# Feed-forward layers reworked: seven-product 2x2 block multiplication for gate and up, new hidden groups, slot and bank plans, and earlier rotary tables

A Trainium2 kernel in Tile, reviewed for correctness before it was run.

## The reference

~~~python
import math
import jax, jax.numpy as jnp
from jax import lax
import numpy as np
D_MODEL = 1024
BATCH = 1
SEQ = 512
DEPTH = 2
N_A_LAYERS = DEPTH // 2
N_B_LAYERS = DEPTH - N_A_LAYERS
CONV_WIDTH = 31
DIFF_HEADS = 8
DIFF_HEAD_DIM = 64
DIFF_V_DIM = 2 * DIFF_HEAD_DIM
ROT_DIM = DIFF_HEAD_DIM // 4
ROPE_THETA = 500000.0
Q_BLOCK = 128
MEM_TOKENS = 256
MEM_HEADS = 4
MEM_HEAD_DIM = D_MODEL // MEM_HEADS
FFN_HIDDEN = -(-(8 * D_MODEL) // (3 * 256)) * 256
RMS_EPS = 1e-6
LN_EPS = 1e-5
SUBLN_EPS = 1e-5
kernel_name = "yoco_conformer_conv_diff_attn_memory_trunk"
def rms_norm(x, g, eps=RMS_EPS):
    xf = x.astype(jnp.float32)
    y = xf * lax.rsqrt(jnp.mean(xf * xf, axis=-1, keepdims=True) + eps)
    return (y * g.astype(jnp.float32)).astype(x.dtype)
def layer_norm(x, g, b, eps=LN_EPS):
    xf = x.astype(jnp.float32)
    mu = jnp.mean(xf, axis=-1, keepdims=True)
    xc = xf - mu
    y = xc * lax.rsqrt(jnp.mean(xc * xc, axis=-1, keepdims=True) + eps)
    return (y * g.astype(jnp.float32) + b.astype(jnp.float32)).astype(x.dtype)
def rope_tables(positions):
    inv_freq = ROPE_THETA ** (-jnp.arange(0, ROT_DIM, 2, dtype=jnp.float32) / ROT_DIM)
    ang = positions.astype(jnp.float32)[..., None] * inv_freq
    return jnp.cos(ang), jnp.sin(ang)
def apply_partial_rope(t, cos, sin):
    half = ROT_DIM // 2
    tf = t.astype(jnp.float32)
    r1 = tf[..., :half]
    r2 = tf[..., half:ROT_DIM]
    c = cos[:, :, None, None, :]
    s = sin[:, :, None, None, :]
    out = jnp.concatenate([r1 * c - r2 * s, r1 * s + r2 * c, tf[..., ROT_DIM:]], axis=-1)
    return out.astype(t.dtype)
def conformer_conv(h, w_pw1, b_pw1, w_dw, b_dw, ln_g, ln_b, w_pw2, b_pw2):
    u = h @ w_pw1 + b_pw1
    a, gate = jnp.split(u, 2, axis=-1)
    u = a * jax.nn.sigmoid(gate)
    u = lax.conv_general_dilated(
        u, w_dw[:, None, :].astype(u.dtype), window_strides=(1,),
        padding=((CONV_WIDTH - 1, 0),),
        dimension_numbers=("NWC", "WIO", "NWC"),
        feature_group_count=D_MODEL) + b_dw
    u = jax.nn.silu(layer_norm(u, ln_g, ln_b))
    return u @ w_pw2 + b_pw2
def shared_kv(x, kv_norm, w_k, w_v, cos, sin):
    B, S, _ = x.shape
    h = rms_norm(x, kv_norm)
    k = apply_partial_rope((h @ w_k).reshape(B, S, DIFF_HEADS, 2, DIFF_HEAD_DIM), cos, sin)
    v = (h @ w_v).reshape(B, S, DIFF_HEADS, DIFF_V_DIM)
    return k, v
def diff_attention(h, k, v, cos, sin, w_q, lq1, lk1, lq2, lk2, subln_g, w_o, lambda_init):
    B, S, _ = h.shape
    q = apply_partial_rope((h @ w_q).reshape(B, S, DIFF_HEADS, 2, DIFF_HEAD_DIM), cos, sin)
    lam = (jnp.exp(jnp.sum(lq1.astype(jnp.float32) * lk1.astype(jnp.float32)))
           - jnp.exp(jnp.sum(lq2.astype(jnp.float32) * lk2.astype(jnp.float32)))
           + lambda_init)
    n_blocks = S // Q_BLOCK
    q_blocks = q.reshape(B, n_blocks, Q_BLOCK, DIFF_HEADS, 2, DIFF_HEAD_DIM).swapaxes(0, 1)
    k_pos = jnp.arange(S)
    scale = DIFF_HEAD_DIM ** -0.5
    def one_block(args):
        blk, qb = args
        q_pos = blk * Q_BLOCK + jnp.arange(Q_BLOCK)
        s = jnp.einsum('bqhcd,bkhcd->bhcqk', qb, k,
                       preferred_element_type=jnp.float32) * scale
        mask = k_pos[None, :] <= q_pos[:, None]
        p = jax.nn.softmax(jnp.where(mask, s, -jnp.inf), axis=-1)
        a = p[:, :, 0] - lam * p[:, :, 1]
        return jnp.einsum('bhqk,bkhe->bqhe', a.astype(v.dtype), v)
    o = lax.map(one_block, (jnp.arange(n_blocks), q_blocks))
    o = o.swapaxes(0, 1).reshape(B, S, DIFF_HEADS, DIFF_V_DIM)
    o = rms_norm(o, subln_g, SUBLN_EPS) * (1.0 - lambda_init)
    return o.reshape(B, S, DIFF_HEADS * DIFF_V_DIM) @ w_o
def memory_cross_attention(h, mem, w_q, w_k, w_v, w_o):
    B, S, _ = h.shape
    M = mem.shape[1]
    q = (h @ w_q).reshape(B, S, MEM_HEADS, MEM_HEAD_DIM)
    k = (mem @ w_k).reshape(B, M, MEM_HEADS, MEM_HEAD_DIM)
    v = (mem @ w_v).reshape(B, M, MEM_HEADS, MEM_HEAD_DIM)
    s = jnp.einsum('bshd,bmhd->bhsm', q, k, preferred_element_type=jnp.float32) * MEM_HEAD_DIM ** -0.5
    p = jax.nn.softmax(s, axis=-1)
    o = jnp.einsum('bhsm,bmhd->bshd', p.astype(v.dtype), v).reshape(B, S, D_MODEL)
    return o @ w_o
def swiglu(h, w_gate, w_up, w_down):
    return (jax.nn.silu(h @ w_gate) * (h @ w_up)) @ w_down
def setup_inputs(seed: int = 0) -> dict:
    key = jax.random.key(seed)
    ks = iter(jax.random.split(key, 40))
    f32 = jnp.float32
    def w(shape, fan_in):
        return jax.random.normal(next(ks), shape, f32) * (fan_in ** -0.5)
    def gain(shape):
        return 1.0 + 0.02 * jax.random.normal(next(ks), shape, f32)
    def small(shape, scale=0.01):
        return scale * jax.random.normal(next(ks), shape, f32)
    D, F, A, Bn = D_MODEL, FFN_HIDDEN, N_A_LAYERS, N_B_LAYERS
    QK = DIFF_HEADS * 2 * DIFF_HEAD_DIM
    VW = DIFF_HEADS * DIFF_V_DIM
    x = jax.random.normal(next(ks), (BATCH, SEQ, D), f32)
    mem = jax.random.normal(next(ks), (BATCH, MEM_TOKENS, D), f32)
    offset = jax.random.randint(next(ks), (BATCH, 1), 0, 1024, dtype=jnp.int32)
    positions = (offset + jnp.arange(SEQ, dtype=jnp.int32)[None, :]).astype(jnp.int32)
    return {
        "x": x, "mem": mem, "positions": positions,
        "norm_mix": gain((DEPTH, D)), "norm_mem": gain((DEPTH, D)),
        "norm_ffn": gain((DEPTH, D)), "norm_final": gain((D,)),
        "conv_w_pw1": w((A, D, 2 * D), D), "conv_b_pw1": small((A, 2 * D)),
        "conv_w_dw": w((A, CONV_WIDTH, D), CONV_WIDTH), "conv_b_dw": small((A, D)),
        "conv_ln_g": gain((A, D)), "conv_ln_b": small((A, D)),
        "conv_w_pw2": w((A, D, D), D), "conv_b_pw2": small((A, D)),
        "kv_norm": gain((D,)), "w_k_shared": w((D, QK), D), "w_v_shared": w((D, VW), D),
        "diff_w_q": w((Bn, D, QK), D),
        "diff_lambda_q1": small((Bn, DIFF_HEAD_DIM), 0.1), "diff_lambda_k1": small((Bn, DIFF_HEAD_DIM), 0.1),
        "diff_lambda_q2": small((Bn, DIFF_HEAD_DIM), 0.1), "diff_lambda_k2": small((Bn, DIFF_HEAD_DIM), 0.1),
        "diff_subln_g": gain((Bn, DIFF_V_DIM)), "diff_w_o": w((Bn, VW, D), VW),
        "mem_w_q": w((DEPTH, D, D), D), "mem_w_k": w((DEPTH, D, D), D),
        "mem_w_v": w((DEPTH, D, D), D), "mem_w_o": w((DEPTH, D, D), D),
        "ffn_w_gate": w((DEPTH, D, F), D), "ffn_w_up": w((DEPTH, D, F), D),
        "ffn_w_down": w((DEPTH, F, D), F),
    }
def reference(x, mem, positions, norm_mix, norm_mem, norm_ffn, norm_final,
              conv_w_pw1, conv_b_pw1, conv_w_dw, conv_b_dw, conv_ln_g, conv_ln_b,
              conv_w_pw2, conv_b_pw2, kv_norm, w_k_shared, w_v_shared,
              diff_w_q, diff_lambda_q1, diff_lambda_k1, diff_lambda_q2, diff_lambda_k2,
              diff_subln_g, diff_w_o, mem_w_q, mem_w_k, mem_w_v, mem_w_o,
              ffn_w_gate, ffn_w_up, ffn_w_down):
    cos, sin = rope_tables(positions)
    k_sh = None
    v_sh = None
    for i in range(DEPTH):
        if i < N_A_LAYERS:
            a = i
            h = rms_norm(x, norm_mix[i])
            x = x + conformer_conv(h, conv_w_pw1[a], conv_b_pw1[a], conv_w_dw[a], conv_b_dw[a],
                                   conv_ln_g[a], conv_ln_b[a], conv_w_pw2[a], conv_b_pw2[a])
        else:
            b = i - N_A_LAYERS
            if b == 0:
                k_sh, v_sh = shared_kv(x, kv_norm, w_k_shared, w_v_shared, cos, sin)
            lambda_init = 0.8 - 0.6 * math.exp(-0.3 * i)
            h = rms_norm(x, norm_mix[i])
            x = x + diff_attention(h, k_sh, v_sh, cos, sin, diff_w_q[b],
                                   diff_lambda_q1[b], diff_lambda_k1[b],
                                   diff_lambda_q2[b], diff_lambda_k2[b],
                                   diff_subln_g[b], diff_w_o[b], lambda_init)
        x = x + memory_cross_attention(rms_norm(x, norm_mem[i]), mem,
                                       mem_w_q[i], mem_w_k[i], mem_w_v[i], mem_w_o[i])
        x = x + swiglu(rms_norm(x, norm_ffn[i]), ffn_w_gate[i], ffn_w_up[i], ffn_w_down[i])
    return rms_norm(x, norm_final)
_drawn_inputs = setup_inputs
def setup_inputs(seed=0):
    import zlib
    import numpy as np
    out = dict(_drawn_inputs(seed))
    spreads = {}
    factors = {'norm_mix': 3.677,
     'norm_mem': 8.0,
     'norm_ffn': 2.945,
     'norm_final': 7.466,
     'conv_b_pw1': 6.162,
     'conv_b_dw': 2.828,
     'conv_ln_g': 3.051,
     'conv_ln_b': 5.756,
     'conv_b_pw2': 3.124,
     'kv_norm': 4.756,
     'diff_lambda_q1': 5.176,
     'diff_lambda_k1': 7.593,
     'diff_lambda_q2': 3.918,
     'diff_lambda_k2': 6.986,
     'diff_subln_g': 24.281}
    for name, (base, spread) in spreads.items():
        noise = np.random.default_rng([zlib.crc32(name.encode()), seed]).standard_normal(out[name].shape)
        drawn = base * np.exp(spread * noise) if base else spread * noise
        out[name] = __import__('jax').numpy.asarray(drawn.astype(out[name].dtype))
    for name, factor in factors.items():
        out[name] = (out[name] * factor).astype(out[name].dtype)
    return out
~~~

## The kernel before

This version passed the check below.

Parts that the change does not touch are left out, as marked.

~~~python
import itertools
import math
from contextlib import ExitStack
from decimal import Decimal, getcontext
import numpy as np
import concourse.bass as bass
import concourse.tile as tile
from concourse import mybir
from concourse.masks import make_identity
from concourse._compat import with_exitstack
F32 = mybir.dt.float32
F32R = mybir.dt.float32r
BF16 = mybir.dt.bfloat16
I32 = mybir.dt.int32
AF = mybir.ActivationFunctionType
ALU = mybir.AluOpType
AX = mybir.AxisListType
PSUM = bass.MemoryType.PSUM
P = 128
D = 1024
KT = D // P
S = 512
NB = S // P
F = 2816
M = 256
CW = 31
H = 8
RMS_EPS = 1e-6
LN_EPS = 1e-5
SUBLN_EPS = 1e-5
LAMBDA_INIT = 0.8 - 0.6 * math.exp(-0.3)
INV_FREQ = [float(np.float32(500000.0 ** (-2 * i / 16))) for i in range(8)]
FFN_GROUPS = [list(range(0, 8)), list(range(8, 16)), list(range(16, 22))]
NEG = -1.0e30
POOL_TAPS = [1, 2, 3, 4, 5, 6]
PE_TAPS = {6: [0, 8, 10, 12, 14, 16], 7: [0, 8, 10, 12, 14, 16, 18, 20, 22, 24, 26, 28]}
WARM = 30
FILL = [4, 5, 2, 2, 1, 2, 2, 6]
getcontext().prec = 60
_PI = Decimal("3.14159265358979323846264338327950288419716939937510582097494459")
def _pieces(value, bits, count):
    out, rest = [], value
    for _ in range(count):
        e = math.floor(math.log2(abs(float(rest))))
        q = Decimal(2) ** (e - bits + 1)
        piece = (rest / q).to_integral_value() * q
        out.append(float(piece))
        rest -= piece
    return out
PERIODS = [(float(1 / p), _pieces(p, bits, count))
           for p, bits, count in ((2 * _PI * 4096, 7, 8), (2 * _PI, 12, 4))]
ROUND = 12582912.0
GLOBAL = {"R": 2, "rs": 2, "ss": 1, "xg": 16}
NSLOT, NBIG = 34, 23
TABLES = {"CT": [32], "ST": [33]}
MEMB = {"e": 4, "sq": 1, "mo": 16}
FFN0B = {"tg": 3, "sg": 3, "tu": 4, "ta": 4, "sq": 2, "ctab": 2, "stab": "ctab", "lq": 2, "lpr": "lq", **TABLES}
FFNB = {"tg": 3, "sg": 3, "tu": 4, "ta": 4, "sq": 2, "gf": 2, "xo": 8}
CONV = {"mkf": 8, "mq": 1, "tg": 2, "sg": 2, "g": 2, "q": 2, "z": "tg", "dq": 2,
        "lss": 1, "msrc": 2, "mks": "msrc", "sq": "dq", "u": 8}
SLOTS = {
    "c": CONV, "c2": CONV, "m0": {"mkf": 8, **MEMB}, "m1": {"fetch": 4, **MEMB}, "f0": FFN0B, "f1": FFNB,
    "d": {"ks": 4, "at": 6, "kr": 1, "sh": 3, "p": 6, "p1": 2, "of": 2, "q": 8, "sq": "sh", **TABLES},
}
MEMG = {"st": 3, "wh": 3, "wl": 3, "mk": 2, "mv": 3, "mq": 4, "mpT": 3}
FFNG = {"st": 4, "wh": 3, "wl": 3, "a": 11}
BIG = {
    "c": {"memx": 4, "st": 5, "wh": 4, "wl": 4, "up": 2, "dg": 2}, "c2": {"memx": 4, "st": 3, "wh": 3, "wl": 3, "sl": 8},
    "m0": MEMG, "m1": MEMG, "f0": FFNG, "f1": FFNG,
    "d": {"st": 3, "wh": 3, "wl": 3, "qs": 2, "o": 7, "vv": 4},
}
MEMP = {"lin": "01", "ms": "23", "out": "04152637", "": "4567"}
FFNP = {"": "01234567"}
CONVP = {"": "0123", "conv": "45", "piv": "67", "silu": "67", "st": "5", "bc": "4", "out": "012356"}
BANKS = {
    "c": CONVP, "c2": CONVP,
    "m0": MEMP, "m1": MEMP, "f0": FFNP, "f1": FFNP,
    "d": {"": "01", "s": "234", "pT": "56", "st": ("pT",), "po": "7", "out": "01234", "q": "01234"},
}
@with_exitstack
def trunk(ctx, tc, xt, memt, rows, taps, pos, norm_final, conv_w_pw1, conv_w_pw2, w_k_shared, w_v_shared,
          diff_w_q, diff_lambda_q1, diff_lambda_k1, diff_lambda_q2, diff_lambda_k2, diff_w_o,
          mem_w_q, mem_w_k, mem_w_v, mem_w_o, ffn_w_gate, ffn_w_up, ffn_w_down, out):
    nc = tc.nc
    V, A, G = nc.vector, nc.scalar, nc.gpsimd
    constp = ctx.enter_context(tc.tile_pool(name="const", bufs=1))
    glob = ctx.enter_context(tc.tile_pool(name="glob", bufs=1))
    dram = ctx.enter_context(tc.tile_pool(name="dram", bufs=1, space=bass.MemoryType.DRAM))
    psum = ctx.enter_context(tc.tile_pool(name="psum", bufs=1, space=PSUM))
    uid = [0]
    cur = {"pinned": False}
    class Products:
        def matmul(self, *args, **kw):
            ins = nc.tensor.matmul(*args, **kw)
            return tc.keep_in_program_order(ins) if cur["pinned"] else ins
        def transpose(self, *args, **kw):
            ins = nc.tensor.transpose(*args, **kw)
            return tc.keep_in_program_order(ins) if cur["pinned"] else ins
    T = Products()
    def nm(s):
        uid[0] += 1
        return f"{s}{uid[0]}"
    def divide(plan, limit):
        slots, n = {}, 0
        for kind, count in plan.items():
            if isinstance(count, list):
                slots[kind] = [count, 0]
            elif not isinstance(count, str):
                slots[kind] = [list(range(n, n + count)), 0]
                n += count
        taken = [i for kind, count in plan.items() if not isinstance(count, str) for i in slots[kind][0]]
        assert len(set(taken)) == len(taken) and max(taken) < limit, (plan, n)
        for kind, other in plan.items():
            if isinstance(other, str):
                slots[kind] = slots[other]
        return slots
    def phase(name):
        banks = {kind: [ids, 0] for kind, ids in BANKS[name].items() if isinstance(ids, str)}
        banks.update({kind: banks[ids[0]] for kind, ids in BANKS[name].items() if not isinstance(ids, str)})
        if cur.get("plan") is not SLOTS[name]:
            cur.update(plan=SLOTS[name], slots=divide(SLOTS[name], NSLOT))
        cur.update(big=divide(BIG[name], NBIG), banks=banks)
    def turn(ring):
        ring[1] += 1
        return ring[0][(ring[1] - 1) % len(ring[0])]
    def const(name, shape, dtype=F32):
        return constp.tile(list(shape), dtype, name=name)
    def tl(name, shape=(P, 512), dtype=F32):
        if name in GLOBAL:
            return glob.tile(list(shape), dtype, tag=name, name=nm(name), bufs=GLOBAL[name])
        if name in cur["big"]:
            return glob.tile(list(shape), dtype, tag=f"big{turn(cur['big'][name])}", name=nm(name), bufs=1)
        return glob.tile(list(shape), dtype, tag=f"slot{turn(cur['slots'][name])}", name=nm(name), bufs=1)
    def pair(name, shape=(P, 512)):
        if name in cur["big"]:
            t = tl(name, [shape[0], 2, *shape[1:]], F32R)
            return t[:, 0], t[:, 1]
        return tl(name, shape, F32R), tl(name, shape, F32R)
    def small(name, shape, dtype=F32):
        return glob.tile(list(shape), dtype, tag="small", name=nm(name), bufs=24)
    def bank(name, shape=(P, 512)):
        b = turn(cur["banks"].get(name) or cur["banks"][""])
        return psum.tile(list(shape), F32, tag=f"bank{b}", name=nm("ps_" + name), bufs=1)
    def f(ap):
        return ap.bitcast(F32)
    ident = const("ident", [P, P])
    make_identity(nc, ident)
    mhalf = const("mhalf", [P, NB])
    V.memset(mhalf, -0.5)
# ... lines 150 to 157 left out
    identb = const("identb", [P, P], BF16)
    V.tensor_copy(identb, ident)
    prm = const("prm", [P, ROWS])
    xT = [const(f"xT{t}", [P, S]) for t in range(KT)]
    def pc(name, i=0):
        c = COL[name] + i
        return prm[:, c:c + 1]
    def weights(src, lo=None):
        a, c = src.shape[0] // P, src.shape[1]
        st = tl("st", (P, a, c))
        nc.sync.dma_start(st, src.rearrange("(a p) c -> p a c", p=P))
        wh = tl("wh", (P, a, c), F32R)
        A.copy(wh, st)
        wl = tl("wl", (P, a, c), F32R)
        (lo or V).tensor_tensor(wl, st, f(wh), op=ALU.subtract)
        return wh, wl
    def split(src, name, shape=(P, 512), lo=None):
        h, l = pair(name, shape)
        A.copy(h, src)
        (lo or V).tensor_tensor(l, src, f(h), op=ALU.subtract)
        return h, l
    def split_scaled(src, scale, name, shape=(P, 512)):
        h, l = pair(name, shape)
        cur["hi"] = A.activation(h, src, AF.Copy, scale=scale).ins
        cur["lo"] = V.scalar_tensor_tensor(l, src, scale, f(h), op0=ALU.mult, op1=ALU.subtract).ins
        return h, l
    def mm3(ps, w, xx, start, stop):
        T.matmul(ps, w[0], xx[0], start=start, stop=False)
        T.matmul(ps, w[0], xx[1], start=False, stop=False)
        T.matmul(ps, w[1], xx[0], start=False, stop=stop)
    def mm3t(ps, xx, w, start, stop):
        T.matmul(ps, xx[0], w[0], start=start, stop=False)
        T.matmul(ps, xx[0], w[1], start=False, stop=False)
        T.matmul(ps, xx[1], w[0], start=False, stop=stop)
    def at(pair, *idx):
        return pair[0][idx], pair[1][idx]
    ALLP = slice(None)
    def linear(W, m, xs, ps, lo=None, w=None):
        k = len(xs)
        w = w or weights(W[:k * P, m * P:(m + 1) * P], lo=lo)
        for i in range(k):
            mm3(ps, at(w, ALLP, i), xs[i], i == 0, i == k - 1)
    def products(name, W, xs, cols, lo=None):
        k = len(xs)
        for m in range(KT):
            ps = bank(name)
            if m % cols == 0:
                w = weights(W[:k * P, m * P:(m + cols) * P], lo=lo)
            for i in range(k):
                mm3(ps, at(w, ALLP, i, slice(m % cols * P, (m % cols + 1) * P)), xs[i], i == 0, i == k - 1)
            yield m, ps
    def rsqrt(v, n):
        y = small("ry", [P, n])
# ... lines 211 to 216 left out
    def rsqrt_sums(ps, scale, eps):
# ... lines 218 to 225 left out
        return y
    def token_sums(ps, sq):
        for i in range(NB):
            ins = T.matmul(ps[:, i, 0:2], sq[:, i * P:(i + 1) * P], ones2, start=True, stop=True)
# ... lines 230 to 234 left out
    class Norm:
        def __init__(self, gain):
            self.gain, self.ss, self.xs = gain, None, []
        def add(self, t, xt):
# ... lines 239 to 256 left out
        def spread(self):
# ... lines 258 to 263 left out
            return ins
    def residual_out(W, ins, norm, bias=None, cols=1, lo=None):
        for m, ps in products("out", W, ins, cols, lo):
            if bias is None:
# ... lines 268 to 272 left out
    def conformer(n1):
# ... lines 274 to 288 left out
        def gated(j):
# ... lines 290 to 292 left out
            wa = weights(W[:, j * P:(j + 1) * P], lo=lo)
            def product(ps, w, ks):
                for k in ks:
                    mm3(ps, at(w, ALLP, k), n0.xs[k], k == 0, k == KT - 1)
            if j == 0:
# ... lines 298 to 316 left out
                with tc.issue_after(cur["spread"]):
                    product(pa, wa, range(3, KT))
            else:
                product(pg, wg, range(KT))
                product(pa, wa, range(KT))
            return lambda: gate(j, pg, pa)
        def gate(j, pg, pa):
            tg, sg, uj = tl("tg"), tl("sg"), tl("u")
            V.tensor_tensor(tg, pg, n0.R, op=ALU.mult)
            cur["gate"] = A.activation(sg, tg, AF.Sigmoid, bias=pc("bpw1", KT + j)).ins
            V.tensor_tensor(pa, pa, n0.R, op=ALU.mult)
            V.scalar_tensor_tensor(uj, pa, pc("bpw1", j), sg, op0=ALU.add, op1=ALU.mult)
            return uj
        wsplit = const("wch", [P, len(PE_TAPS), CW], F32R), const("wcl", [P, len(PE_TAPS), CW], F32R)
        def conv(j):
            def wt(s):
                return wcol[:, j, CW - 1 - s:CW - s]
            acc = bank("conv")
            g = tl("g")
            G.tensor_copy(g[:, 0:1], pc("bdw", j))
            A.activation(g[:, 1:], u[j][:, :S - 1], AF.Identity, scale=wt(1), bias=pc("bdw", j))
            taps = PE_TAPS.get(j, [0])
            for s in POOL_TAPS[1:]:
# ... lines 340 to 344 left out
            if j in PE_TAPS:
                up = split(u[j], "up")
                for t0 in range(0, len(taps), 4):
                    part = taps[t0:t0 + 4]
                    dg = pair("dg", [P, 4, P])
                    with tc.issue_after(cur["gate"]):
                        for i, s in enumerate(part):
                            for d, w in zip(dg, wsplit):
                                A.activation(d[:, i, :], ident, AF.Copy, scale=f(w[:, j - KT + len(PE_TAPS), CW - 1 - s:CW - s]))
                    for i, s in enumerate(part):
                        mm3(acc[:, s:], at(dg, ALLP, i), at(up, ALLP, slice(0, S - s)), s == 0, s == taps[-1])
            else:
                A.activation(acc, u[j], AF.Copy, scale=wt(0))
            for s in range(1, CW):
                if s not in POOL_TAPS and s not in taps:
                    V.scalar_tensor_tensor(acc[:, s:], u[j][:, :S - s], wt(s), acc[:, s:],
                                           op0=ALU.mult, op1=ALU.add)
            V.tensor_tensor(u[j], acc, g, op=ALU.add)
        pm, ss = [bank("piv"), None], tl("lss")
        def deviations(j, eng):
            V.scalar_tensor_tensor(u[j], pm[0], -2.0, u[j], op0=ALU.mult, op1=ALU.add)
            if j == 0:
                A.activation(ss, u[j], AF.Square)
            else:
                q = tl("dq")
                A.activation(q, u[j], AF.Square)
                eng.tensor_tensor(ss, ss, q, op=ALU.add)
        half = KT // 2
        kv = memory_kv()
        first = [gated(0)]
        with tc.issue_after(n0.rooted), tc.issue_after(cur["spread"]):
            first.append(gated(1))
        u = [first[0]()]
        for j in range(KT):
            if j == 0:
                u.append(first[1]())
                with tc.issue_after(cur["spread"]):
                    u.append(gated(2)())
            elif j + 2 < KT:
                u.append(gated(j + 2)())
            if j == 2:
                w = wcol[:, KT - len(PE_TAPS):, :]
                G.tensor_copy(wsplit[0], w)
                G.tensor_tensor(wsplit[1], w, f(wsplit[0]), op=ALU.subtract)
            conv(j)
            centre = T.matmul(pm[j // half], pivm, u[j], start=j % half == 0, stop=j % half == half - 1)
            if j == half - 1:
                pm[1] = bank("piv")
                for jj in range(half):
                    deviations(jj, G)
            elif j >= half:
                deviations(j, G if j < KT - 2 else V)
            with tc.issue_after(n0.rooted), tc.issue_after(cur["spread"]):
                for _ in range(FILL[j]):
                    next(kv)
        mq, q2 = tl("mq"), tl("dq")
        A.copy(mq, pm[1])
        V.tensor_tensor(pm[0], mq, pm[0], op=ALU.subtract)
        A.activation(q2, pm[0], AF.Square)
        squares = V.scalar_tensor_tensor(ss, q2, -float(D // P), ss, op0=ALU.mult, op1=ALU.add)
        pst = bank("st", [P, NB, 4])
        token_sums(pst, ss)
        pR = bank("bc")
        broadcast_rows(rsqrt_sums(pst, 1.0 / D, LN_EPS), pR)
        with tc.issue_after(squares.ins):
            for j in range(KT):
                V.tensor_tensor(u[j], u[j], pm[0], op=ALU.subtract)
        phase("c2")
        sl = []
        for j in range(KT):
            z, s_ = tl("z"), bank("silu")
            V.tensor_tensor(z, u[j], pR, op=ALU.mult)
            A.activation(s_, z, AF.Silu, scale=pc("lng", j), bias=pc("lnb", j))
            sl.append(split(s_, "sl"))
        with tc.issue_after(centre.ins):
            for _ in kv:
                pass
        residual_out(conv_w_pw2[0], sl, n1, bias="bpw2", lo=G)
    memk, memv = [[], []], [[], []]
    def memory_kv():
        memx = []
        for t in range(0, KT, 2):
            src = tl("msrc", (P, 2, M))
            nc.sync.dma_start(src, memt[t * P:(t + 2) * P, :].rearrange("(a p) m -> p a m", p=P))
            hl = split(src, "memx", (P, 2, M))
            memx += [at(hl, ALLP, 0), at(hl, ALLP, 1)]
        def keep(L, lst, ps):
            if L == 0:
                t = tl("mkf", ps.shape)
                A.copy(t, ps)
            else:
                s_ = tl("mks", list(ps.shape))
                A.copy(s_, ps)
                t = dram.tile(list(ps.shape), F32, name=nm("mkd"))
                nc.sync.dma_start(t, s_)
            lst.append(t)
        for L, m2 in [(L, m2) for L in range(2) for m2 in range(KT // 2)]:
            ps = bank("mk", [P, 2, M])
            for mi in range(2):
                linear(mem_w_k[L], 2 * m2 + mi, memx, ps[:, mi, :], lo=G)
                if mi == 0:
                    yield
            keep(L, memk[L], ps)
            yield
        for L, n in [(L, n) for L in range(2) for n in range(2)]:
            pss = [bank("mv"), bank("mv")]
            for c in range(4):
                w = weights(mem_w_v[L][c * 256:(c + 1) * 256, n * 512:(n + 1) * 512], lo=G)
                for i in range(2):
                    for kk in range(2):
                        k = 2 * c + kk
                        mm3t(pss[i], at(memx[k], ALLP, slice(i * P, (i + 1) * P)), at(w, ALLP, kk),
                             k == 0, k == KT - 1)
                if c < 3:
                    yield
            for i in range(2):
                keep(L, memv[L], pss[i])
            yield
    def memory_attention(L, n, nxt):
        sc = small("sc", [P, NB])
        V.tensor_scalar(sc, n.r, 1.0 / 16.0, None, op0=ALU.mult)
        o, mv = [], []
        def fetch(src, shape):
            if L == 0:
                return src
            t = tl("fetch", shape)
            nc.sync.dma_start(t, src)
            return t
        for h in range(4):
            hl = split(fetch(memk[L][h], (P, 2, M)), "mk", (P, 2, M), lo=G)
            mk = [at(hl, ALLP, 0), at(hl, ALLP, 1)]
            if h % 2 == 0:
                mv = [split(fetch(memv[L][h + mb], (P, 512)), "mv", lo=G) for mb in range(2)]
            q = []
            for m in (2 * h, 2 * h + 1):
                ps = bank("lin")
                linear(mem_w_q[L], m, n.xs, ps)
                q.append(split(ps, "mq"))
            pn = []
            for i2 in range(2):
                ps = bank("ms", [P, 2, M])
                for ii in range(2):
                    i = 2 * i2 + ii
                    for kk in range(2):
                        mm3t(ps[:, ii, :], at(q[kk], ALLP, slice(i * P, (i + 1) * P)), mk[kk], kk == 0, kk == 1)
                mx, nb, su, rc = (small(z, [P, 2]) for z in ("mx", "nb", "su", "rc"))
                V.tensor_reduce(mx, ps, axis=AX.X, op=ALU.max)
                V.scalar_tensor_tensor(nb, mx, -1.0, sc[:, 2 * i2:2 * i2 + 2], op0=ALU.mult, op1=ALU.mult)
                e = tl("e", (P, 2, M))
                for ii in range(2):
                    i = 2 * i2 + ii
                    A.activation(e[:, ii, :], ps[:, ii, :], AF.Exp, scale=sc[:, i:i + 1],
                                 bias=nb[:, ii:ii + 1], accum_out=su[:, ii:ii + 1])
                V.reciprocal(rc, su)
                for ii in range(2):
                    V.tensor_scalar(e[:, ii, :], e[:, ii, :], rc[:, ii:ii + 1], None, op0=ALU.mult)
                pn.append(e)
            pT = []
            for mb in range(2):
                ps = bank("mpT")
                for i in range(NB):
                    T.transpose(ps[:, i * P:(i + 1) * P], pn[i // 2][:, i % 2, mb * P:(mb + 1) * P], ident)
                pT.append(split(ps, "mpT"))
            for dd in range(2):
                ps = bank("mo")
                c0 = (h % 2) * M + dd * P
                for mb in range(2):
                    mm3(ps, at(mv[mb], ALLP, slice(c0, c0 + P)), pT[mb], mb == 0, mb == 1)
                o.append(split(ps, "mo"))
        residual_out(mem_w_o[L], o, nxt)
    def gate_up(L, n, fts):
        a = []
        for t in fts:
            pg, pu = bank("gu"), bank("gu")
            linear(ffn_w_gate[L], t, n.xs, pg, lo=G)
            linear(ffn_w_up[L], t, n.xs, pu)
            tg, sg, tu, ta = tl("tg"), tl("sg"), tl("tu"), tl("ta")
            V.tensor_tensor(tg, pg, n.R, op=ALU.mult)
            A.activation(sg, tg, AF.Silu)
            V.tensor_tensor(tu, pu, n.R, op=ALU.mult)
            V.tensor_tensor(ta, tu, sg, op=ALU.mult)
            a.append(split(ta, "a"))
        return a
    def ffn0(n, nxt):
        for fts in FFN_GROUPS:
            a = gate_up(0, n, fts)
            if fts is FFN_GROUPS[0]:
                cur["tables"] = rotary_tables()
                cur["nlam"] = minus_lambda()
                cur["halves"] = half_masks()
            for m in range(KT):
                ps = bank("down")
                linear(ffn_w_down[0][fts[0] * P:(fts[-1] + 1) * P, :], m, a, ps)
                V.tensor_tensor(xT[m], ps, xT[m], op=ALU.add)
                if fts is FFN_GROUPS[-1]:
                    nxt.add(m, xT[m])
        nxt.finish()
    def ffn1(n):
        gf = [tl("gf") for _ in range(2)]
        for i in range(2):
            nc.scalar.dma_start(gf[i], norm_final[i * 512:(i + 1) * 512].unsqueeze(0).to_broadcast([P, 512]))
        xo = [[tl("xo") for _ in range(2)] for _ in range(NB)]
        sums_all = const("sums", [P, NB, 3])
        V.memset(sums_all, 0.0)
        sums = [iter([sums_all[:, i, c:c + 1] for c in range(3)]) for i in range(NB)]
        xg = []
        for fts in FFN_GROUPS:
            a = gate_up(1, n, fts)
            if fts is FFN_GROUPS[0]:
                for c in range(2):
                    for i in range(NB):
                        ps = bank("tr")
                        for t in range(4):
                            T.transpose(ps[:, t * P:(t + 1) * P], xT[4 * c + t][:, i * P:(i + 1) * P], ident)
                        A.copy(xo[i][c], ps)
            last, nk = fts is FFN_GROUPS[-1], len(fts)
            for c in range(2):
                pss = [bank("fin") for _ in range(NB)]
                w = []
                for k in range(0, nk, 2):
                    r0 = (fts[0] + k) * P
                    w.append(weights(ffn_w_down[1][r0:r0 + 2 * P, c * 512:(c + 1) * 512]))
                def product(i, k, z=ALLP, ps=None):
                    mm3t(ps or pss[i][:, z], at(a[k], ALLP, slice(i * P, (i + 1) * P)),
                         at(w[k // 2], ALLP, k % 2, z), k == 0, k == nk - 1)
                def residual(i, ps, z):
                    xi = xo[i][c][:, z]
                    V.tensor_tensor(xi, ps, xi, op=ALU.add)
                    if last:
                        A.activation(tl("sq")[:, z], xi, AF.Square, accum_out=next(sums[i]))
                        (G if c == 0 else V).tensor_tensor(xg[c][i][:, z], xi, gf[c][:, z], op=ALU.mult)
                if not last:
                    for k2 in range(0, nk, 2):
                        for i in range(NB):
                            product(i, k2)
                            product(i, k2 + 1)
                    for i in range(NB):
                        residual(i, pss[i], ALLP)
                    continue
                xg.append([tl("tu" if c else "ta") for _ in range(NB)])
                for i in range(NB):
                    if i < NB - 1 or c == 0:
                        for k in range(nk):
                            product(i, k)
                        residual(i, pss[i], ALLP)
                    else:
                        for z in (slice(0, 256), slice(256, 512)):
                            ps = pss[i] if z.start == 0 else bank("fin")
                            for k in range(nk):
                                product(i, k, z, ps[:, z])
                            residual(i, ps[:, z], z)
                    if c == 1:
                        v = small("fv", [P, 1])
                        V.tensor_reduce(v, sums_all[:, i, :], axis=AX.X, op=ALU.add)
                        V.tensor_scalar(v, v, 1.0 / D, RMS_EPS, op0=ALU.mult, op1=ALU.add)
                        y = rsqrt(v, 1)
                        for z in range(2):
                            if i == NB - 2 and z == 1:
                                A.activation(xo[i][z], xg[z][i], AF.Copy, scale=y)
                            else:
                                V.tensor_scalar(xo[i][z], xg[z][i], y, None, op0=ALU.mult)
                            nc.sync.dma_start(out[0, i * P:(i + 1) * P, z * 512:(z + 1) * 512], xo[i][z])
    def rotary_tables():
        posi, posf = small("posi", [P, NB], I32), small("posf", [P, NB])
        nc.scalar.dma_start(posi, pos)
        V.tensor_copy(posf, posi)
        red, k, s1, s2 = (const(z, [P, NB, 8]) for z in ("red", "kper", "sin1", "sin2"))
        for i in range(8):
            V.tensor_scalar(red[:, :, i], posf, INV_FREQ[i], None, op0=ALU.mult)
        for inv, parts in PERIODS:
            V.tensor_scalar(k, red, inv, None, op0=ALU.mult)
            V.tensor_scalar(k, k, ROUND, None, op0=ALU.add)
            V.tensor_scalar(k, k, -ROUND, None, op0=ALU.add)
            for part in parts:
                V.scalar_tensor_tensor(red, k, -part, red, op0=ALU.mult, op1=ALU.add)
        V.tensor_scalar(red, red, math.pi, -math.pi, op0=ALU.min, op1=ALU.max)
        A.activation(s1, red, AF.Sin)
        A.activation(s2, red, AF.Sin, scale=0.5)
        V.tensor_tensor(s2, s2, s2, op=ALU.mult)
        V.tensor_scalar(s2, s2, -2.0, 1.0, op0=ALU.mult, op1=ALU.add)
        ctab, stab = tl("ctab", (P, NB, P)), tl("stab", (P, NB, P))
        G.memset(ctab, 1.0)
        G.memset(stab, 0.0)
        for c in (0, 8, 64, 72):
            V.tensor_copy(ctab[:, :, c:c + 8], s2)
            V.tensor_scalar(stab[:, :, c:c + 8], s1, 1.0 if c % 64 == 0 else -1.0, None, op0=ALU.mult)
        tabs = []
        for src, name in ((ctab, "CT"), (stab, "ST")):
            ps = bank("st")
            for i in range(NB):
                T.transpose(ps[:, i * P:(i + 1) * P], src[:, i, :], ident)
            dst = tl(name)
            A.copy(dst, ps)
            tabs.append(dst)
        return tabs
    def minus_lambda():
        lq, lpr = tl("lq", (P, 4, 64)), tl("lpr", (P, 2, 64))
        for i, ap in enumerate((diff_lambda_q1, diff_lambda_k1, diff_lambda_q2, diff_lambda_k2)):
            nc.scalar.dma_start(lq[:, i, :], ap.to_broadcast([P, 64]))
        lsum, lexp, nlam = const("lsum", [P, 2]), const("lexp", [P, 2]), const("nlam", [P, 1])
        for i in range(2):
            V.tensor_tensor(lpr[:, i, :], lq[:, 2 * i, :], lq[:, 2 * i + 1, :], op=ALU.mult)
        V.tensor_reduce(lsum, lpr, axis=AX.X, op=ALU.add)
        A.activation(lexp, lsum, AF.Exp)
        V.tensor_tensor(nlam, lexp[:, 1:2], lexp[:, 0:1], op=ALU.subtract)
        V.tensor_scalar(nlam, nlam, -LAMBDA_INIT, None, op0=ALU.add)
        return nlam
    HALF = [slice(0, 64), slice(64, P)]
    def half_masks():
        maskh, identh = (const(z, [P, 2, P], BF16) for z in ("maskh", "identh"))
        for c in range(2):
# ... lines 656 to 659 left out
    SWAP = [(i + 8) % 16 if i < 16 else i for i in range(32)]
    def diff_attention(n3, n4):
        CT, ST = cur["tables"]
        nlam = cur["nlam"]
        gsub = const("gsub", [P, 1])
        V.tensor_scalar(gsub, pc("sub"), 1.0 - LAMBDA_INIT, None, op0=ALU.mult)
        V.tensor_tensor(CT, CT, n3.R, op=ALU.mult)
        V.tensor_tensor(ST, ST, n3.R, op=ALU.mult)
        def rope(ps, name):
            src, sin, sh = tl(name), tl("sh"), tl("sh")
            V.tensor_tensor(sin, ps, ST, op=ALU.mult)
            V.tensor_tensor(ps, ps, CT, op=ALU.mult)
            V.stream_shuffle(sh, sin, SWAP)
            V.tensor_tensor(src, ps, sh, op=ALU.add)
            return src
        qr = []
        for h in range(H):
            ps = bank("q")
            linear(diff_w_q[0], h, n3.xs, ps)
            qr.append(rope(ps, "q"))
        cur["pinned"] = True
        xs = [split_scaled(xT[t], pc("kv", t), "xg") for t in range(KT)]
        maskh, identh = cur["halves"]
        kp, vp, o, out_ps = {}, {}, {}, {}
        def keys(h):
            def run(w):
                ps = bank("k")
                for i in range(KT):
                    mm3(ps, at(w, ALLP, i), xs[i], i == 0, i == KT - 1)
                    yield 3 * S
                kp[h] = split(rope(ps, "kr"), "ks")
            return (lambda: weights(w_k_shared[:, h * P:(h + 1) * P])), run
        vw = {}
        def values(n, half):
            def load():
                if half == 0:
                    vw[n] = [weights(w_v_shared[c * 512:(c + 1) * 512, n * 256:(n + 1) * 256]) for c in range(2)]
                return vw[n]
            def run(w):
                if half == 0:
                    vp[n] = tl("vv", (P, NB, 256), F32R), tl("vv", (P, NB, 256), F32R)
                vh, vl = vp[n]
                both = bank("v", [P, 2, 256])
                for i in (2 * half, 2 * half + 1):
                    ps = both[:, i % 2, :]
                    for k in range(KT):
                        mm3t(ps, at(xs[k], ALLP, slice(i * P, (i + 1) * P)), at(w[k // 4], ALLP, k % 4),
                             k == 0, k == KT - 1)
                        yield 3 * 256
                for i in (2 * half, 2 * half + 1):
                    ps, r = both[:, i % 2, :], n3.r[:, i:i + 1]
                    A.activation(vh[:, i, :], ps, AF.Copy, scale=r)
                    V.scalar_tensor_tensor(vl[:, i, :], ps, r, f(vh[:, i, :]), op0=ALU.mult, op1=ALU.subtract)
            return load, run
        def early(m2):
            def run(w):
                for m in (2 * m2, 2 * m2 + 1):
                    ps = bank("part")
                    for i in range(4):
                        mm3(ps, at(w, ALLP, i, slice(m % 2 * P, (m % 2 + 1) * P)), o[i], i == 0, i == 3)
                        yield 3 * S
                    V.tensor_tensor(xT[m], ps, xT[m], op=ALU.add)
            return (lambda: weights(diff_w_o[0][:4 * P, m2 * 256:(m2 + 1) * 256])), run
        def late(m2, ms, heads):
            def run(w):
                for m in ms:
                    if heads[0] == 4:
                        out_ps[m] = bank("out"), w
                    for i in heads:
                        mm3(out_ps[m][0], at(w, ALLP, i - 4, slice(m % 2 * P, (m % 2 + 1) * P)), o[i],
                            i == 4, i == 7)
                        yield 3 * S
            return (lambda: weights(diff_w_o[0][4 * P:, m2 * 256:(m2 + 1) * 256])), run
        HELD = 5
        units = [values(0, 0), values(0, 1), keys(2), keys(3), values(1, 0), values(1, 1), keys(4), keys(5),
# ... lines 735 to 745 left out
        COLS = 16 * 24 * 256 + 6 * 24 * S + 8 * 12 * S + HELD * 9 * S
# ... lines 747 to 754 left out
        class Head:
# ... lines 756 to 772 left out
            def products(self, i, pss):
                w = (i + 1) * P
                N = max(w, 256)
# ... lines 776 to 840 left out
        PLAN = ((0, "S3"), (.05, "T0"), (0, "T1"), (.13, "N"), (.03, "S2"), (.10, "A0"), (0, "T2"), (.12, "R"),
                (.08, "S1"), (.08, "A1"), (0, "T3"), (.12, "A2"), (.12, "A3"), (.17, ""))
        LAST = ((0, "T0"), (0, "T1"), (.10, "N"), (.06, "A0"), (0, "T2"), (.08, "A1"), (0, "T3"), (.06, "R"), (.04, "A2"),
# ... lines 844 to 883 left out
_PARAMS = [("mix", "norm_mix"), ("mem", "norm_mem"), ("ffn", "norm_ffn"), ("bpw1", "conv_b_pw1"),
           ("bdw", "conv_b_dw"), ("lng", "conv_ln_g"), ("lnb", "conv_ln_b"), ("bpw2", "conv_b_pw2"),
           ("kv", "kv_norm"), ("sub", "diff_subln_g")]
_COUNT = {"mix": 16, "mem": 16, "ffn": 16, "bpw1": 16, "sub": 1}
COL, ROWS = {}, 0
# ... lines 889 to 891 left out
_PLAIN = ["norm_final", "conv_w_pw1", "conv_w_pw2", "w_k_shared", "w_v_shared",
          "diff_w_q", "diff_lambda_q1", "diff_lambda_k1", "diff_lambda_q2", "diff_lambda_k2", "diff_w_o",
          "mem_w_q", "mem_w_k", "mem_w_v", "mem_w_o", "ffn_w_gate", "ffn_w_up", "ffn_w_down"]
_INS = ["xt", "memt", "rows", "taps", "pos"] + _PLAIN
# ... lines 896 to 903 left out
def build(shapes):
# ... lines 905 to 907 left out
    for name in _INS:
        shape, dt = shapes[name]
        args.append(nc.dram_tensor(f"in_{name}_dram", shape, mybir.dt.from_np(dt), kind="ExternalInput").ap())
    args.append(nc.dram_tensor("out_0_dram", (1, S, D), F32, kind="ExternalOutput").ap())
# ... lines 912 to 921 left out
~~~

## The change

The change cuts TensorE work in both feed-forward layers by computing pairs of gate and up tiles with a Winograd-style 2x2 block scheme: seven half-size products instead of eight. Partial sums are passed between PSUM banks with ScalarE copies, and later products accumulate on top of them. The hidden dimension is regrouped into 6+6+6+4 tiles, with the first pair still multiplied in the ordinary way. To make room, the rotary tables and lambda move into the first memory-attention phase, and the last layer keeps its transposed residual in the `xT` tiles.

~~~diff
--- before.py
+++ after.py
@@ -29,9 +29,10 @@
 LN_EPS = 1e-5
 SUBLN_EPS = 1e-5
 LAMBDA_INIT = 0.8 - 0.6 * math.exp(-0.3)
 INV_FREQ = [float(np.float32(500000.0 ** (-2 * i / 16))) for i in range(8)]
-FFN_GROUPS = [list(range(0, 8)), list(range(8, 16)), list(range(16, 22))]
+FFN_GROUPS = [list(range(0, 6)), list(range(6, 12)), list(range(12, 18)), list(range(18, 22))]
+PLAIN_PAIRS = 1
 NEG = -1.0e30
 POOL_TAPS = [1, 2, 3, 4, 5, 6]
 PE_TAPS = {6: [0, 8, 10, 12, 14, 16], 7: [0, 8, 10, 12, 14, 16, 18, 20, 22, 24, 26, 28]}
 WARM = 30
@@ -53,25 +54,25 @@
 GLOBAL = {"R": 2, "rs": 2, "ss": 1, "xg": 16}
 NSLOT, NBIG = 34, 23
 TABLES = {"CT": [32], "ST": [33]}
 MEMB = {"e": 4, "sq": 1, "mo": 16}
-FFN0B = {"tg": 3, "sg": 3, "tu": 4, "ta": 4, "sq": 2, "ctab": 2, "stab": "ctab", "lq": 2, "lpr": "lq", **TABLES}
-FFNB = {"tg": 3, "sg": 3, "tu": 4, "ta": 4, "sq": 2, "gf": 2, "xo": 8}
+FFNB = {"xop": 16, "raw": 13, "sg": 2, "p5": 1, "sq": "xop"}
 CONV = {"mkf": 8, "mq": 1, "tg": 2, "sg": 2, "g": 2, "q": 2, "z": "tg", "dq": 2,
         "lss": 1, "msrc": 2, "mks": "msrc", "sq": "dq", "u": 8}
 SLOTS = {
-    "c": CONV, "c2": CONV, "m0": {"mkf": 8, **MEMB}, "m1": {"fetch": 4, **MEMB}, "f0": FFN0B, "f1": FFNB,
+    "c": CONV, "c2": CONV, "m0": {"mkf": 8, **MEMB, "ctab": 3, "stab": "ctab", "lq": "ctab", "lpr": "ctab", **TABLES},
+    "m1": {"fetch": 4, **MEMB}, "f0": {**FFNB, **TABLES}, "f1": {**FFNB, "gf": 2, "fx": "xop"},
     "d": {"ks": 4, "at": 6, "kr": 1, "sh": 3, "p": 6, "p1": 2, "of": 2, "q": 8, "sq": "sh", **TABLES},
 }
 MEMG = {"st": 3, "wh": 3, "wl": 3, "mk": 2, "mv": 3, "mq": 4, "mpT": 3}
-FFNG = {"st": 4, "wh": 3, "wl": 3, "a": 11}
+FFNG = {"w": 15, "a": 8, "xh": "a"}
 BIG = {
     "c": {"memx": 4, "st": 5, "wh": 4, "wl": 4, "up": 2, "dg": 2}, "c2": {"memx": 4, "st": 3, "wh": 3, "wl": 3, "sl": 8},
     "m0": MEMG, "m1": MEMG, "f0": FFNG, "f1": FFNG,
     "d": {"st": 3, "wh": 3, "wl": 3, "qs": 2, "o": 7, "vv": 4},
 }
 MEMP = {"lin": "01", "ms": "23", "out": "04152637", "": "4567"}
-FFNP = {"": "01234567"}
+FFNP = {"": "45670123"}
 CONVP = {"": "0123", "conv": "45", "piv": "67", "silu": "67", "st": "5", "bc": "4", "out": "012356"}
 BANKS = {
     "c": CONVP, "c2": CONVP,
     "m0": MEMP, "m1": MEMP, "f0": FFNP, "f1": FFNP,
@@ -463,8 +464,12 @@
     def memory_attention(L, n, nxt):
         sc = small("sc", [P, NB])
         V.tensor_scalar(sc, n.r, 1.0 / 16.0, None, op0=ALU.mult)
         o, mv = [], []
+        if L == 0:
+            cur["tables"] = rotary_tables()
+            cur["nlam"] = minus_lambda()
+            cur["halves"] = half_masks()
         def fetch(src, shape):
             if L == 0:
                 return src
             t = tl("fetch", shape)
@@ -511,63 +516,168 @@
                 for mb in range(2):
                     mm3(ps, at(mv[mb], ALLP, slice(c0, c0 + P)), pT[mb], mb == 0, mb == 1)
                 o.append(split(ps, "mo"))
         residual_out(mem_w_o[L], o, nxt)
-    def gate_up(L, n, fts):
-        a = []
-        for t in fts:
-            pg, pu = bank("gu"), bank("gu")
-            linear(ffn_w_gate[L], t, n.xs, pg, lo=G)
-            linear(ffn_w_up[L], t, n.xs, pu)
-            tg, sg, tu, ta = tl("tg"), tl("sg"), tl("tu"), tl("ta")
-            V.tensor_tensor(tg, pg, n.R, op=ALU.mult)
-            A.activation(sg, tg, AF.Silu)
-            V.tensor_tensor(tu, pu, n.R, op=ALU.mult)
-            V.tensor_tensor(ta, tu, sg, op=ALU.mult)
-            a.append(split(ta, "a"))
+    HS = S // 2
+    def wtile(src):
+        a, c = src.shape[0] // P, src.shape[1]
+        st = tl("raw", (P, a, c))
+        nc.sync.dma_start(st, src.rearrange("(a p) c -> p a c", p=P))
+        return split(st, "w", (P, a, c))
+    def block_operands(n):
+        shape = (P, 2, HS)
+        def blocks(half):
+            xb = [tl("xh", (P, 2, 2, HS)) for _ in range(2)]
+            for i in range(4):
+                t = 4 * half + i
+                V.scalar_tensor_tensor(xb[i // 2][:, :, i % 2, :], xT[t].rearrange("p (l c) -> p l c", l=2),
+                                       pc(*n.gain(t)), n.R.rearrange("p (l c) -> p l c", l=2),
+                                       op0=ALU.mult, op1=ALU.mult)
+            return [[xb[i][:, l] for i in range(2)] for l in range(2)]
+        def operand(name, tiles):
+            return [split(t, name, shape) for t in tiles]
+        def minus(dst, a, b):
+            for d, p, q in zip(dst, a, b):
+                V.tensor_tensor(d, p, q, op=ALU.subtract)
+        b11, b12 = blocks(0)
+        yield operand("xop", b11)
+        both = tl("xh", (P, 2, 2, HS))
+        t = [both[:, i] for i in range(2)]
+        minus(t, b12, b11)
+        yield operand("xop", t)
+        b21, b22 = blocks(1)
+        minus(t, b22, t)
+        yield operand("xop", t)
+        yield operand("xop", b21)
+        minus(b12, b22, b12)
+        yield operand("xg", b12)
+        yield operand("xg", b22)
+        minus(b21, b21, t)
+        yield operand("xg", b21)
+    def block_weights(W, t):
+        shape = (P, KT // 2, P)
+        def raw(j, half):
+            st = tl("raw", shape)
+            src = W[half * D // 2:(half + 1) * D // 2, (t + j) * P:(t + j + 1) * P]
+            nc.sync.dma_start(st, src.rearrange("(a p) c -> p a c", p=P))
+            return st
+        a11 = raw(0, 0)
+        yield split(a11, "w", shape)
+        a21, a22, s1 = raw(1, 0), raw(1, 1), tl("raw", shape)
+        V.tensor_tensor(s1, a21, a22, op=ALU.add)
+        yield split(s1, "w", shape)
+        V.tensor_tensor(a21, a11, a21, op=ALU.subtract)
+        V.tensor_tensor(a11, s1, a11, op=ALU.subtract)
+        yield split(a11, "w", shape)
+        a12 = raw(0, 1)
+        yield split(a12, "w", shape)
+        yield split(a21, "w", shape)
+        V.tensor_tensor(a12, a12, a11, op=ALU.subtract)
+        yield split(a12, "w", shape)
+        yield split(a22, "w", shape)
+    def gate_up_pair(L, xo, t):
+        ws = [block_weights(W, t) for W in (ffn_w_gate[L], ffn_w_up[L])]
+        a = [pair("a") for _ in range(2)]
+        def product(ps, p, start):
+            for z in range(2):
+                w = next(ws[z])
+                for k in range(KT // 2):
+                    x = at(xo[p][k // 2], ALLP, k % 2)
+                    for i, (l, r) in enumerate(((0, 0), (0, 1), (1, 0))):
+                        T.matmul(ps[:, z, :], w[l][:, k], x[r], start=start and z == k == i == 0,
+                                 stop=z == 1 and k == KT // 2 - 1 and i == 2, skip_group_check=True)
+        def block(ps, j, l):
+            sg = tl("sg", (P, HS))
+            A.activation(sg, ps[:, 0, :], AF.Silu)
+            V.tensor_tensor(ps[:, 1, :], ps[:, 1, :], sg, op=ALU.mult)
+            h, lw = (z[:, l * HS:(l + 1) * HS] for z in a[j])
+            A.copy(h, ps[:, 1, :])
+            V.tensor_tensor(lw, ps[:, 1, :], f(h), op=ALU.subtract)
+        c11, p5, c12, c22, c21 = (bank("gu", [P, 2, HS]) for _ in range(5))
+        product(c11, 0, True)
+        A.copy(c12, c11)
+        product(p5, 1, True)
+        s5 = tl("p5", (P, 2, HS))
+        A.copy(s5, p5)
+        product(c12, 2, False)
+        A.copy(c22, c12)
+        product(c11, 3, False)
+        block(c11, 0, 0)
+        product(c22, 4, False)
+        A.copy(c21, c22)
+        product(c12, 5, False)
+        V.tensor_tensor(c22, c22, s5, op=ALU.add)
+        block(c22, 1, 1)
+        V.tensor_tensor(c12, c12, s5, op=ALU.add)
+        block(c12, 0, 1)
+        product(c21, 6, False)
+        block(c21, 1, 0)
         return a
+    def gate_up_plain(L, n, t):
+        ps = [bank("gu"), bank("gu")]
+        for p, W in zip(ps, (ffn_w_gate[L], ffn_w_up[L])):
+            w = [wtile(W[c * D // 2:(c + 1) * D // 2, t * P:(t + 1) * P]) for c in range(2)]
+            for k in range(KT):
+                mm3(p, at(w[k // 4], ALLP, k % 4), n.xs[k], k == 0, k == KT - 1)
+        sg = tl("sg")
+        V.tensor_tensor(ps[0], ps[0], n.R, op=ALU.mult)
+        A.activation(sg, ps[0], AF.Silu)
+        V.tensor_tensor(ps[1], ps[1], n.R, op=ALU.mult)
+        V.tensor_tensor(ps[1], ps[1], sg, op=ALU.mult)
+        return split(ps[1], "a")
+    def gate_up(L, n):
+        operands = block_operands(n)
+        xo = list(itertools.islice(operands, 4))
+        for fts in FFN_GROUPS:
+            a = []
+            for t in fts[::2]:
+                if t < 2 * PLAIN_PAIRS:
+                    a += [gate_up_plain(L, n, t), gate_up_plain(L, n, t + 1)]
+                else:
+                    xo += operands
+                    a += gate_up_pair(L, xo, t)
+            yield fts, a
     def ffn0(n, nxt):
-        for fts in FFN_GROUPS:
-            a = gate_up(0, n, fts)
-            if fts is FFN_GROUPS[0]:
-                cur["tables"] = rotary_tables()
-                cur["nlam"] = minus_lambda()
-                cur["halves"] = half_masks()
+        for fts, a in gate_up(0, n):
             for m in range(KT):
+                if m % 2 == 0:
+                    w = [wtile(ffn_w_down[0][t * P:(t + 2) * P, m * P:(m + 2) * P]) for t in fts[::2]]
                 ps = bank("down")
-                linear(ffn_w_down[0][fts[0] * P:(fts[-1] + 1) * P, :], m, a, ps)
+                for k in range(len(fts)):
+                    mm3(ps, at(w[k // 2], ALLP, k % 2, slice(m % 2 * P, (m % 2 + 1) * P)), a[k],
+                        k == 0, k == len(fts) - 1)
                 V.tensor_tensor(xT[m], ps, xT[m], op=ALU.add)
                 if fts is FFN_GROUPS[-1]:
                     nxt.add(m, xT[m])
         nxt.finish()
     def ffn1(n):
         gf = [tl("gf") for _ in range(2)]
         for i in range(2):
             nc.scalar.dma_start(gf[i], norm_final[i * 512:(i + 1) * 512].unsqueeze(0).to_broadcast([P, 512]))
-        xo = [[tl("xo") for _ in range(2)] for _ in range(NB)]
+        xo = [[xT[4 * c + i] for c in range(2)] for i in range(NB)]
         sums_all = const("sums", [P, NB, 3])
         V.memset(sums_all, 0.0)
         sums = [iter([sums_all[:, i, c:c + 1] for c in range(3)]) for i in range(NB)]
         xg = []
-        for fts in FFN_GROUPS:
-            a = gate_up(1, n, fts)
+        for fts, a in gate_up(1, n):
             if fts is FFN_GROUPS[0]:
                 for c in range(2):
+                    turned = []
                     for i in range(NB):
                         ps = bank("tr")
                         for t in range(4):
-                            T.transpose(ps[:, t * P:(t + 1) * P], xT[4 * c + t][:, i * P:(i + 1) * P], ident)
-                        A.copy(xo[i][c], ps)
+                            T.matmul(ps[:, t * P:(t + 1) * P], xT[4 * c + t][:, i * P:(i + 1) * P], ident,
+                                     start=t == 0, stop=t == 3, is_transpose=True, skip_group_check=True)
+                        turned.append(ps)
+                    for i in range(NB):
+                        A.copy(xo[i][c], turned[i])
             last, nk = fts is FFN_GROUPS[-1], len(fts)
             for c in range(2):
                 pss = [bank("fin") for _ in range(NB)]
-                w = []
-                for k in range(0, nk, 2):
-                    r0 = (fts[0] + k) * P
-                    w.append(weights(ffn_w_down[1][r0:r0 + 2 * P, c * 512:(c + 1) * 512]))
+                w = [wtile(ffn_w_down[1][t * P:(t + 1) * P, c * 512:(c + 1) * 512]) for t in fts]
                 def product(i, k, z=ALLP, ps=None):
                     mm3t(ps or pss[i][:, z], at(a[k], ALLP, slice(i * P, (i + 1) * P)),
-                         at(w[k // 2], ALLP, k % 2, z), k == 0, k == nk - 1)
+                         at(w[k], ALLP, 0, z), k == 0, k == nk - 1)
                 def residual(i, ps, z):
                     xi = xo[i][c][:, z]
                     V.tensor_tensor(xi, ps, xi, op=ALU.add)
                     if last:
@@ -580,9 +690,9 @@
                             product(i, k2 + 1)
                     for i in range(NB):
                         residual(i, pss[i], ALLP)
                     continue
-                xg.append([tl("tu" if c else "ta") for _ in range(NB)])
+                xg.append([tl("fx") for _ in range(NB)])
                 for i in range(NB):
                     if i < NB - 1 or c == 0:
                         for k in range(nk):
                             product(i, k)
~~~

## The check

The check is the build for the chip, then a run in the instruction-level simulator with its race detector on. The run must end, and the outputs must be finite and agree with the reference within bounds. The ways it can end:

A. it passes
B. a data race: two accesses to the same memory (SBUF, PSUM or DRAM) that nothing orders, a PSUM bank conflict among them
C. a semaphore race: a wait that different increments can meet, or an increment or clear that is not ordered with a wait and can change what the wait sees
D. deadlock or hang: instructions wait on each other for ever, whether the build finds the cycle, the simulator stops, or the run times out
E. NaN or inf turns up in an output or on the way
F. wrong values: finite, but they differ from the reference by more than the check allows
G. a read of memory that was never written or still holds another tile's data, or an access out of bounds
H. the build refuses the kernel: no space, an operand or instruction that the hardware rules do not allow, or a check of the builder such as low-precision accumulation
I. the chip stops the program with an error

## The review, before the run

**Written-bits under seeded accumulation (least trusted place).** `A.copy(c12, c11)` followed by `product(c12, 2, False)` adds only where the bank's written-bits are set. The Trainium skill's PSUM page says that ScalarE writes leave the bits alone and that a start clears the whole bank. So `c12`, `c22` and `c21` need banks whose last TensorE use covered all 512 columns.
- In m0 and m1, "out" visits 0,4,1,5,2,6,3,7 with full-width groups, so all eight banks are set.
- The norm's token sums then spoil bits. They fall to the default ring "4567", assuming the hidden `finish` runs inside the memory phase.
- `FFNP` starts "4567", and the plain pair opens exactly four full-width groups there, which repairs them.
- The pair at t=2 gets c11=0, p5=1, c12=2, c22=3, c21=4. Banks 2 and 3 are set by "out", bank 4 by the plain pair.
- The pair at t=4 gets 5,6,7,0,1. Its seeded banks 7, 0 and 1 are set.
- Later "down" and "fin" groups that come before a pair are full-width. In ffn1 the eight "tr" banks are rewritten by eight "fin" groups before the next pair.
- `start and z == k == i == 0` starts once per bank, so the up half overwrites on cleared bits and sets them. Tile orders same-bank accesses within a tile, so z=1 cannot overtake that start.

**Algebra.** Weights come out as A11, S1, S2, A12, S3, S4, A22. Operands come out as B11, T1, T2, B21, T3, B22, B21−T2.
- c11 = P1+P2.
- c12 = P1+P6+P3+P5.
- c22 = P1+P6+P7+P5.
- c21 = P1+P6+P7−P4, with the sign held in the last operand.
- Each copy precedes the next change of its source. `A.copy(c21, c22)` comes before `s5` is added to c22. The (j, l) arguments to `block` match.

**In-place updates.** `a21` becomes S3 before `a11` becomes S2, and S4 uses the new `a11`. `minus(b21, b21, t)` sees T2 in `t`. Tile orders the write-after-reads.

**Slots.**
- f0 and f1 take 16+13+2+1+2 = 34. m0 takes 8+4+1+16+3+2 = 34. FFNG takes 15+8 = 23. All fit.
- CT and ST stay in slots 32 and 33 through f0. `mkf` keeps slots 0–7 from the conv phases.
- A pair takes 10 raw tiles (ring 13) and 14 `w` tiles (ring 15, each used at once).
- `xh` takes turns 0–4 of the `a` ring. The first `a` tile to return to turn 0 belongs to pair t=2, after `xo += operands` has issued every use of `xh`.
- The last three operands take 12 `xg` tiles, requested after the plain pair, the last reader of `n.xs`.
- `sq` and `fx` reuse `xop` only after the final pair. In ffn1 the 33rd turn lands on `fx` for c=0, i=0, whose scaling was already issued. No slot waits on later code.

**Residual in `xT`.** Both `blocks` calls read `xT` within the first four operands. In ffn1, all sixteen transposes of a column half are issued before any `A.copy(xo[i][c], turned[i])` overwrites that half.

**Shapes and engine rules.** Raw tiles hold 4x128, 2x256 or 1x512, always 512 fp32. Each VectorE instruction has at most one PSUM input. PSUM writes from ScalarE and VectorE are fp32. The matmul operands of the block products and the down products are F32R, written as F32R by `split` or `block`. Both halves of each `a` tile are written before use.

**Transposes.** Only t=0 starts, so later quarters land on cleared bits and overwrite. The operand order matches out = in.T @ identity.

**Numerics.** The added sums have at most four terms and keep the high/low split, so rounding error grows by a small factor. R is applied in the operands for block pairs and after the product for plain ones, exactly once each.

**Remaining doubt.** The hidden `Norm.gain` call form, the phase in which `finish` runs, builder acceptance of `skip_group_check`, and the tolerance.

A 0.84, B 0.01, C 0.01, D 0.03, E 0.01, F 0.05, G 0.01, H 0.03, I 0.01

Forecast: A

## The result

The version passed the check.

## An earlier try

An earlier version of this change deadlocked:

~~~text
DeadlockException: Deadlock detected!
Tile gf2014_11281 (needed by I-11283, InstDMACopy from kernel.py::654) is waiting for a slot of tag 'slot32' of pool 'glob' (bufs=1); all of that tag's slots are held by CT435_2613.
Tile gf2015_11282 (needed by I-11284, InstDMACopy from kernel.py::654) is waiting for a slot of tag 'slot33' of pool 'glob' (bufs=1); all of that tag's slots are held by ST437_2620.
Tile a695_3867 (needed by I-4093, InstTensorCopy from kernel.py::593) is waiting for a slot of tag 'big15' of pool 'glob' (bufs=1); all of that tag's slots are held by a648_3708.
Tile a730_4136 (needed by I-4294, InstTensorCopy from kernel.py::593) is waiting for a slot of tag 'big16' of pool 'glob' (bufs=1); all of that tag's slots are held by a660_3786.
Tile raw846_4940 (needed by I-4941, InstDMACopy from kernel.py::561) is waiting for a slot of tag 'slot17' of pool 'glob' (bufs=1); all of that tag's slots are held by raw805_4633.
Tile raw849_4959 (needed by I-4960, InstDMACopy from kernel.py::561) is waiting for a slot of tag 'slot19' of pool 'glob' (bufs=1); all of that tag's slots are held by raw809_4668.
[cut]
~~~

From that version to this one:

~~~diff
--- before.py
+++ after.py
@@ -619,26 +619,27 @@
             for k in range(KT):
                 mm3(p, at(w[k // 4], ALLP, k % 4), n.xs[k], k == 0, k == KT - 1)
         sg = tl("sg")
         V.tensor_tensor(ps[0], ps[0], n.R, op=ALU.mult)
         A.activation(sg, ps[0], AF.Silu)
         V.tensor_tensor(ps[1], ps[1], n.R, op=ALU.mult)
         V.tensor_tensor(ps[1], ps[1], sg, op=ALU.mult)
         return split(ps[1], "a")
     def gate_up(L, n):
-        xo = None
+        operands = block_operands(n)
+        xo = list(itertools.islice(operands, 4))
         for fts in FFN_GROUPS:
             a = []
             for t in fts[::2]:
                 if t < 2 * PLAIN_PAIRS:
                     a += [gate_up_plain(L, n, t), gate_up_plain(L, n, t + 1)]
                 else:
-                    xo = xo or list(block_operands(n))
+                    xo += operands
                     a += gate_up_pair(L, xo, t)
             yield fts, a
     def ffn0(n, nxt):
         for fts, a in gate_up(0, n):
             for m in range(KT):
                 if m % 2 == 0:
                     w = [wtile(ffn_w_down[0][t * P:(t + 2) * P, m * P:(m + 2) * P]) for t in fts[::2]]
                 ps = bank("down")
                 for k in range(len(fts)):
~~~

## Why

**The `a` ring, where an earlier try decides.** `FFNG = {"w": 15, "a": 8, "xh": "a"}` puts `w` on big0–14 and lets `a` and `xh` take turns over big15–22. `block_operands` takes five `xh` tiles, and each hidden tile takes one `a` tile. A group of six keeps all its `a` tiles until the down products have read them.

In the earlier try the plain pair came first, so its `a` tiles took turns 0 and 1 (big15, big16). `list(block_operands(n))` then took turns 2–6. The pair at t=2 took turn 7 (big22) and turn 8, which is big15 again. The pair at t=4 began at turn 9, big16.

The tool text agrees: `a695` waits for big15, held by `a648`, and `a730` waits for big16, held by `a660`. One pair names 34 tiles after its two `a` tiles (14 `w`, 10 `raw`, 4 `sg`, 1 `p5`, 5 banks). That carries `a695`, the second tile of t=2, to `a730`, the first of t=4.

In code order `a648` is written first, then `a695`, then the down products that read both. `a695` waited for `a648`. `a648` waited for its last down reads, and the m=1 product among them needs bank 3. That bank was still held by `c22` of t=2, whose reader `block(c22, 1, 1)` writes `a695`. The `gf` and `raw` lines lie later in code order and fit as consequences; they were not traced link by link.

Now `list(itertools.islice(operands, 4))` takes all five `xh` at turns 0–4 before the plain pair. The group's `a` tiles take turns 5–10: big20, 21, 22, 15, 16, 17, all different. The holders of big15–17 are `xh` tiles whose last reads are issued by `xo += operands`, earlier in code. Later groups take at most six of eight slots, and each holder's readers come earlier in code.

Stopping at four also places the `xg` requests after the plain pair. The last three operands take `xg`, which appears to hold `n.xs` (the `Norm` body is left out). Here, as in the earlier try, they are requested after the plain pair has read `n.xs`. Taking all seven up front was not run.

**Seeded accumulation.** `A.copy(c12, c11)` followed by products without a start adds only where the written-bits are set. The plain pair opens banks 4–7 with full-width starts. The pair at t=2 then seeds banks 2, 3 and 4, and the pair at t=4 seeds 7, 0 and 1. Banks 2 and 3 were last used by "out", banks 4 and 7 by the plain pair, and banks 0 and 1 by `c11` and `p5` of the pair at t=2, whose two halves together cover all 512 columns.

The old ring order `"01234567"` would have seeded banks 6 and 7 at t=2. On the printed turns of the first memory phase, 18 default-ring turns precede the norm's sums, so those would land in bank 6. That assumes no hidden turn and that the norm finishes inside the phase. Cleared bits there would make a product overwrite its seed: finite, wrong values. Not run.

**Residual in `xT`.** `xo[i][c]` is now `xT[4 * c + i]`, and the four transposes of each column block `i` read all four tiles of that half. All sixteen are issued before `A.copy(xo[i][c], turned[i])`. Copying inside the first loop would overwrite `xT[4 * c]` before the next column block read it. Not run.

**Copies of running sums.** `A.copy(c21, c22)` stands before `V.tensor_tensor(c22, c22, s5, op=ALU.add)`. Swapped, c21 would carry an extra P5 term, the S1·T1 product kept in `s5`.

**Not settled.** No run isolates the bank order, the copy order or the `xg` timing. The pass shows only that all of them hold together. The margin to the error bound is not printed.

## On a chip

The Trainium skill's page "PSUM — Partial Sum Buffer" reports that ScalarE writes leave the written-bits alone on trn2 and that bits persist from earlier matmuls, which is what the seeded banks rely on. It also calls zero the only seed safe whichever way the bits stand, so a chip run would test that every seeded bank really has its bits set. No chip run is shown.

## The review in hindsight

The forecast was right. Two counts carried it.

The first is the bank walk: "The pair at t=2 gets c11=0, p5=1, c12=2, c22=3, c21=4", with the remark that the plain pair repairs banks 4–7. This gives a likely reason for the new ring order.

The second is the slot line: "The first `a` tile to return to turn 0 belongs to pair t=2, after `xo += operands` has issued every use of `xh`." That is the very ring on which the earlier try deadlocked, and the count holds.

One place is thin. The review checked that `xh` is finished when the ring wraps, but did not write out that the group's own six `a` tiles, plain pair included, fall on six different slots. In the earlier order it was the plain pair's `a` tiles, not `xh`, that held the slots. "No slot waits on later code" is true, but for the `a` ring it is asserted more than shown.

## What to carry to other kernels

When a short-lived scratch kind shares a slot ring with tiles that live until a group ends, write down the turn number of every tile in code order and check that no slot is asked for again while a tile of the unfinished group still holds it. Moving the scratch requests ahead of the first long-lived tile can remove a deadlock without adding a slot, as the two versions here show. When matmuls add onto a PSUM bank seeded by another engine, trace the last TensorE use of that bank across phase borders and check that the bits of every seeded column are set in every seeded quadrant.
